# Reordering of routing, ranking and the first gather before the expert loop, with finer readiness signals and new PSUM bank assignments

A Trainium2 kernel in raw Bass, reviewed for correctness before it was run.

## The reference

~~~python
import math
import jax, jax.numpy as jnp
from jax import lax
import numpy as np
D_MODEL = 1024
BATCH = 1
SEQ = 256
DEPTH = 1
HEAD_DIM = 64
A_Q_HEADS = D_MODEL // HEAD_DIM
A_KV_HEADS = A_Q_HEADS // 4
A_HALF_WINDOW = 128
B_GROUPS = ((128, 1), (512, 4), (2048, 16))
B_HEADS_PER_GROUP = 4
B_N_HEADS = B_HEADS_PER_GROUP * len(B_GROUPS)
TOTAL_BIAS_HEADS = A_Q_HEADS + B_N_HEADS
N_BUCKETS = 32
MAX_DISTANCE = 1024
N_EXPERTS = 32
TOP_K = 4
D_FF = D_MODEL
SWIGLU_LIMIT = 7.0
SWIGLU_ALPHA = 1.702
EPS = 1e-5
NEG_INF = -1e30
A_Q_W = A_Q_HEADS * HEAD_DIM
A_KV_W = A_KV_HEADS * HEAD_DIM
B_QKV_W = B_N_HEADS * HEAD_DIM
B_OUT_W = B_HEADS_PER_GROUP * HEAD_DIM
IN_WIDTHS = (A_Q_W, A_KV_W, A_KV_W, B_QKV_W, B_QKV_W, B_QKV_W, D_MODEL, D_MODEL)
IN_WIDTH = sum(IN_WIDTHS)
kernel_name = "hybrid_gated_window_dilated_attn_moe"
def rmsnorm(x, g):
    xf = x.astype(jnp.float32)
    y = xf * lax.rsqrt(jnp.mean(xf * xf, axis=-1, keepdims=True) + EPS)
    return (y * g.astype(jnp.float32)).astype(x.dtype)
def t5_buckets(rel):
    half = N_BUCKETS // 2
    max_exact = half // 2
    ret = np.where(rel > 0, half, 0)
    n = np.abs(rel)
    large = max_exact + (np.log(np.maximum(n, 1) / max_exact)
                         / np.log(MAX_DISTANCE / max_exact) * (half - max_exact)).astype(np.int32)
    large = np.minimum(large, half - 1)
    return (ret + np.where(n < max_exact, n, large)).astype(np.int32)
def banded_attention(q, k, v, half_window, dilation, bias_table, sink, valid_len):
    n, L, hkv, g, dh = q.shape
    W = half_window
    nb = L // W
    qb = q.reshape(n, nb, W, hkv, g, dh)
    def band(t):
        tp = jnp.pad(t, ((0, 0), (W, W), (0, 0), (0, 0))).reshape(n, nb + 2, W, hkv, dh)
        return jnp.concatenate([tp[:, :-2], tp[:, 1:-1], tp[:, 2:]], axis=2)
    kb, vb = band(k), band(v)
    off = np.arange(3 * W)[None, :] - W - np.arange(W)[:, None]
    kpos = np.arange(nb)[:, None] * W + np.arange(3 * W)[None, :] - W
    mask = (np.abs(off) <= W)[None] & ((kpos >= 0) & (kpos < valid_len))[:, None, :]
    bias = bias_table[t5_buckets(off * dilation)].astype(jnp.float32)
    bias = jnp.transpose(bias, (2, 0, 1)).reshape(hkv, g, 1, W, 3 * W)
    s = jnp.einsum('nbqhgd,nbkhd->nhgbqk', qb, kb).astype(jnp.float32) * (dh ** -0.5) + bias
    s = jnp.where(mask, s, NEG_INF)
    m = jnp.max(s, axis=-1, keepdims=True)
    if sink is not None:
        sk = sink.astype(jnp.float32).reshape(hkv, g, 1, 1, 1)
        m = jnp.maximum(m, sk)
    p = jnp.exp(s - m)
    denom = jnp.sum(p, axis=-1, keepdims=True)
    if sink is not None:
        denom = denom + jnp.exp(sk - m)
    out = jnp.einsum('nhgbqk,nbkhd->nbqhgd', p / denom, vb.astype(jnp.float32)).astype(q.dtype)
    lse = (m + jnp.log(denom))[..., 0]
    return out.reshape(n, L, hkv, g, dh), lse.reshape(n, hkv, g, L)
def windowed_gqa(q, k, v, sinks, rel_bias):
    b, s = q.shape[:2]
    qg = q.reshape(b, s, A_KV_HEADS, A_Q_HEADS // A_KV_HEADS, HEAD_DIM)
    out, _ = banded_attention(qg, k, v, A_HALF_WINDOW, 1, rel_bias[:, :A_Q_HEADS], sinks, s)
    return out.reshape(b, s, A_Q_W)
def dilated_attention(q, k, v, rel_bias):
    b, s = q.shape[:2]
    H = B_HEADS_PER_GROUP
    outs, lses = [], []
    for gi, (window, dil) in enumerate(B_GROUPS):
        hw = window // (2 * dil)
        L = s // dil
        Lp = -(-L // hw) * hw
        def to_sub(t):
            t = t.reshape(b, L, dil, H, HEAD_DIM).transpose(0, 2, 1, 3, 4).reshape(b * dil, L, H, HEAD_DIM)
            return jnp.pad(t, ((0, 0), (0, Lp - L), (0, 0), (0, 0)))
        c0 = A_Q_HEADS + gi * H
        o, l = banded_attention(to_sub(q[:, :, gi])[:, :, :, None], to_sub(k[:, :, gi]), to_sub(v[:, :, gi]),
                                hw, dil, rel_bias[:, c0:c0 + H], None, L)
        o = o[:, :L, :, 0].reshape(b, dil, L, H, HEAD_DIM).transpose(0, 2, 1, 3, 4).reshape(b, s, H, HEAD_DIM)
        l = l[:, :, 0, :L].reshape(b, dil, H, L).transpose(0, 3, 1, 2).reshape(b, s, H)
        outs.append(o)
        lses.append(l)
    w = jax.nn.softmax(jnp.stack(lses, axis=0), axis=0)
    y = jnp.sum(w[..., None] * jnp.stack(outs, axis=0).astype(jnp.float32), axis=0)
    return y.astype(q.dtype).reshape(b, s, B_OUT_W)
def moe(h, router_w, router_b, w_gate, b_gate, w_up, b_up, w_down, b_down):
    b, s, d = h.shape
    hf = h.reshape(b * s, d)
    logits = (hf @ router_w + router_b).astype(jnp.float32)
    top_val, top_idx = lax.top_k(logits, TOP_K)
    probs = jax.nn.softmax(top_val, axis=-1)
    combine = jnp.sum(jax.nn.one_hot(top_idx, N_EXPERTS, dtype=jnp.float32) * probs[..., None], axis=1)
    y = jnp.zeros((b * s, d), jnp.float32)
    for e in range(N_EXPERTS):
        gate = jnp.minimum(hf @ w_gate[e] + b_gate[e], SWIGLU_LIMIT)
        up = jnp.clip(hf @ w_up[e] + b_up[e], -SWIGLU_LIMIT, SWIGLU_LIMIT)
        act = gate * jax.nn.sigmoid(SWIGLU_ALPHA * gate) * (up + 1.0)
        y = y + combine[:, e:e + 1] * (act @ w_down[e] + b_down[e])
    return y.astype(h.dtype).reshape(b, s, d)
def setup_inputs(seed: int = 0) -> dict:
    key = jax.random.key(seed)
    ks = jax.random.split(key, 20)
    nrm = jax.random.normal
    f32 = jnp.float32
    Ly = DEPTH
    return {
        "x": nrm(ks[0], (BATCH, SEQ, D_MODEL), f32),
        "norm_mix": 1.0 + 0.02 * nrm(ks[1], (Ly, D_MODEL), f32),
        "w_in": nrm(ks[2], (Ly, D_MODEL, IN_WIDTH), f32) * D_MODEL ** -0.5,
        "b_in": 0.02 * nrm(ks[3], (Ly, IN_WIDTH), f32),
        "sinks": 0.5 * nrm(ks[4], (Ly, A_Q_HEADS), f32),
        "rel_bias": 0.2 * nrm(ks[5], (N_BUCKETS, TOTAL_BIAS_HEADS), f32),
        "w_branch_a": nrm(ks[6], (Ly, A_Q_W, D_MODEL), f32) * A_Q_W ** -0.5,
        "w_branch_b": nrm(ks[7], (Ly, B_OUT_W, D_MODEL), f32) * B_OUT_W ** -0.5,
        "w_out": nrm(ks[8], (Ly, D_MODEL, D_MODEL), f32) * D_MODEL ** -0.5,
        "norm_ffn": 1.0 + 0.02 * nrm(ks[9], (Ly, D_MODEL), f32),
        "router_w": nrm(ks[10], (Ly, D_MODEL, N_EXPERTS), f32) * D_MODEL ** -0.5,
        "router_b": 0.01 * nrm(ks[11], (Ly, N_EXPERTS), f32),
        "w_gate": nrm(ks[12], (Ly, N_EXPERTS, D_MODEL, D_FF), f32) * D_MODEL ** -0.5,
        "b_gate": 0.01 * nrm(ks[13], (Ly, N_EXPERTS, D_FF), f32),
        "w_up": nrm(ks[14], (Ly, N_EXPERTS, D_MODEL, D_FF), f32) * D_MODEL ** -0.5,
        "b_up": 0.01 * nrm(ks[15], (Ly, N_EXPERTS, D_FF), f32),
        "w_down": nrm(ks[16], (Ly, N_EXPERTS, D_FF, D_MODEL), f32) * D_FF ** -0.5,
        "b_down": 0.01 * nrm(ks[17], (Ly, N_EXPERTS, D_MODEL), f32),
        "norm_final": 1.0 + 0.02 * nrm(ks[18], (D_MODEL,), f32),
    }
def reference(x, norm_mix, w_in, b_in, sinks, rel_bias, w_branch_a, w_branch_b, w_out,
              norm_ffn, router_w, router_b, w_gate, b_gate, w_up, b_up, w_down, b_down, norm_final):
    b, s, _ = x.shape
    split_points = [int(c) for c in np.cumsum(IN_WIDTHS)[:-1]]
    for layer in range(DEPTH):
        h = rmsnorm(x, norm_mix[layer])
        proj = h @ w_in[layer] + b_in[layer]
        qa, ka, va, qb, kb, vb, ga, gb = jnp.split(proj, split_points, axis=-1)
        ya = windowed_gqa(qa.reshape(b, s, A_Q_HEADS, HEAD_DIM),
                          ka.reshape(b, s, A_KV_HEADS, HEAD_DIM),
                          va.reshape(b, s, A_KV_HEADS, HEAD_DIM),
                          sinks[layer], rel_bias)
        grp = (b, s, len(B_GROUPS), B_HEADS_PER_GROUP, HEAD_DIM)
        yb = dilated_attention(qb.reshape(grp), kb.reshape(grp), vb.reshape(grp), rel_bias)
        merged = (jax.nn.sigmoid(ga) * (ya @ w_branch_a[layer])
                  + jax.nn.sigmoid(gb) * (yb @ w_branch_b[layer]))
        x = x + merged @ w_out[layer]
        h2 = rmsnorm(x, norm_ffn[layer])
        x = x + moe(h2, router_w[layer], router_b[layer], w_gate[layer], b_gate[layer],
                    w_up[layer], b_up[layer], w_down[layer], b_down[layer])
    return rmsnorm(x, norm_final)
_drawn_inputs = setup_inputs
def setup_inputs(seed=0):
    import zlib
    import numpy as np
    out = dict(_drawn_inputs(seed))
    spreads = {}
    factors = {'sinks': 64.0,
     'b_gate': 25.131,
     'b_up': 36.86,
     'b_down': 24.117,
     'norm_final': 24.43,
     'norm_mix': 2.826,
     'router_b': 4.802}
    for name, (base, spread) in spreads.items():
        noise = np.random.default_rng([zlib.crc32(name.encode()), seed]).standard_normal(out[name].shape)
        drawn = base * np.exp(spread * noise) if base else spread * noise
        out[name] = __import__('jax').numpy.asarray(drawn.astype(out[name].dtype))
    for name, factor in factors.items():
        out[name] = (out[name] * factor).astype(out[name].dtype)
    return out
~~~

## The kernel before

This version passed the check below.

Parts that the change does not touch are left out, as marked.

~~~python
from contextlib import ExitStack
import numpy as np
import concourse.bass as bass
from concourse import mybir
F32 = mybir.dt.float32
F32R = mybir.dt.float32r
I32 = mybir.dt.int32
ALU = mybir.AluOpType
ACT = mybir.ActivationFunctionType
AX = mybir.AxisListType
P = 128
BANK = 512
S, D = 256, 1024
TT = S // P
KC = D // P
DH = 64
QA, KVA = 16, 4
HB, NG = 4, 3
DILATION = (1, 4, 16)
B_HALF = 64
A_HALF = 128
NU = QA + HB * NG
BUCKETS, MAX_DISTANCE = 32, 1024
E, TOPK = 32, 4
CAP = 64
PASSES = S // CAP
FAR = 1000.0
LIMIT, ALPHA, EPS, NEG = 7.0, 1.702, 1e-5, -1e30
SCALE = DH ** -0.5
T_QA, T_KA, T_VA, T_QB, T_KB, T_VB, T_GA, T_GB, T_END = np.cumsum(
    [0, QA * DH, KVA * DH, KVA * DH, HB * NG * DH, HB * NG * DH, HB * NG * DH, D, D]) // P
IN_WIDTH = int(T_END) * P
SLOT = 2 * D
PIECE = SLOT // KC
_QA, _KA, _VA, _QB, _KB, _VB, _GA, _GB, _WB = (int(t) * P // PIECE for t in (
    T_QA, T_KA, T_VA, T_QB, T_KB, T_VB, T_GA, T_GB, T_END))
ORDER = [*range(_QB, _GA), *range(_KA, _QB), *range(_QA, _KA), *range(_GA, _WB)]
Q_B, K_B, V_B, K_A, V_A, Q_A, GATE_A, GATE_B, W_B = *(ORDER.index(p) for p in (_QB, _KB, _VB, _KA, _VA, _QA, _GA, _GB)), _WB
W_A = W_B + 1
W_OUT = W_A + D // PIECE
N_PIECES = W_OUT + D // PIECE
RAW, SPLIT = 3, 3
WARM = 12
PARTS = 2
HALF = KC // PARTS
LOADS = 3 * PARTS
RING = 5
PASS_LOADS = E * LOADS
PAIRS = E // 2
TURN_EXPERTS = 10
HEAD = 2
TURNS = (E - HEAD) // TURN_EXPERTS
TAIL = 3 * (E - 2)
MATRICES = [(e, j) for e in range(E - 2) for j in range(3)] + [
    (E - 2, 0), (E - 2, 1), (E - 1, 0), (E - 1, 1), (E - 2, 2), (E - 1, 2)]
OPENING = [0, 1, 2, HALF, HALF + 2, KC]
BY_PARTS = (E - 4, E - 3)
SPLITS = [2] * RING + [len(OPENING) - 1] * 2 + [2, 2, 2, 2]
EARLY = {2 * RING + 1: 0, 2 * RING + 2: 1, 2 * RING + 4: 2}
ROUNDS = 3 * TURN_EXPERTS // RING
assert 3 * TURN_EXPERTS % RING == 0 and HEAD + TURNS * TURN_EXPERTS == E and HEAD % 2 == 0
def t5_buckets(rel):
    half = BUCKETS // 2
    exact = half // 2
    n = np.abs(rel)
    large = exact + (np.log(np.maximum(n, 1) / exact) / np.log(MAX_DISTANCE / exact) * (half - exact)).astype(np.int32)
    return (np.where(rel > 0, half, 0) + np.where(n < exact, n, np.minimum(large, half - 1))).astype(np.int32)
def constants():
# ... lines 69 to 80 left out
def build(nc, io, out, scratch):
    def chunk(k):
        return slice(k * P, (k + 1) * P)
    def in_order(o):
# ... lines 85 to 91 left out
    B_PAIRS = 2 * NG
    N_PAIRS = B_PAIRS + QA // 2
    FIRST_SLOT = K_A
    MIXED = 2 + QA // 2
# ... lines 96 to 103 left out
    N_GATE = W_B - GATE_A
    ctx = ExitStack()
    def sem(name):
        return ctx.enter_context(nc.semaphore(name))
    def area(at):
        here = [at]
        def place(name, shape, dt=F32):
# ... lines 111 to 114 left out
    with ctx:
        psum = ctx.enter_context(nc.psum_tensor("psum", [P, 8 * BANK], F32))
# ... lines 117 to 142 left out
        PROBS = 4
# ... lines 144 to 260 left out
            "qkv_copied", "values_copied", "keys_done", "gate_copied"))
        scores_up, logits_done, exps_done, norm_done = (sem(n) for n in (
            "scores_up", "logits_done", "exps_done", "norm_done"))
        turned_up, turned_copied, weighed = (sem(n) for n in ("turned_up", "turned_copied", "weighed"))
        gates_done, mix_hi_done, mix_lo_done, branch_b_up, branch_b_done = (sem(n) for n in (
            "gates_done", "mix_hi_done", "mix_lo_done", "branch_b_up", "branch_b_done"))
        products_done, sum_done, merged_hi_done, merged_lo_done = (sem(n) for n in (
            "products_done", "sum_done", "merged_hi_done", "merged_lo_done"))
        moe_in, gain_in, h2_left, h2_right, h2T_up, h2T_left, h2T_right, logits_up, shift_done, exp_done = (sem(n) for n in (
            "moe_in", "gain_in", "h2_left", "h2_right", "h2T_up", "h2T_left", "h2T_right", "logits_up", "shift_done",
            "exp_done"))
        once_done = sem("once_done")
        router_done, above_done, edge_done, count_up = (sem(n) for n in (
            "router_done", "above_done", "edge_done", "count_up"))
        chosen_done, rank_up, passes_done, weight_done, weightT_up, weightT_done = (sem(n) for n in (
            "chosen_done", "rank_up", "passes_done", "weight_done", "weightT_up", "weightT_done"))
        place_in = [sem(f"place_in{i}") for i in range(RING)]
        parts_in = [sem(f"parts_in{i}") for i in range(len(BY_PARTS) * PARTS)]
        tail_in = [sem(f"tail_in{i}") for i in range(8)]
        last_in = [sem(f"last_in{i}") for i in range(2)]
        used = sem("used")
        first_used, early_in = sem("first_used"), [sem(f"early_in{i}") for i in range(len(EARLY))]
        xT_half, gu_half = sem("xT_half"), sem("gu_half")
        gather_half = sem("gather_half")
        pick_done, spread_done, gather_up, xT_done, spreadT_up, spreadT_done = (sem(n) for n in (
# ... lines 286 to 310 left out
                return m // 3 * LOADS + (0 if kind < 2 else 2 * PARTS) + of_expert
            return TAIL // 3 * LOADS + (0, 0, 2 * PARTS, 2 * PARTS, 4 * PARTS, 5 * PARTS)[m - TAIL] + of_expert
        PROJ, SCORE, TURN, PV = (0, 1), (2, 3), (4, 5), (6, 7)
        BRANCH_B, BRANCH_A = (2, 3, 1, 0), (2, 3)
        GU_BIAS, COLUMNS, TABLE = 4, 6, 7
        FIRST_BANKS = ((0, 6), (1, 7))
        def proj_out(p, k):
            if p < len(FIRST_BANKS):
                return bank(FIRST_BANKS[p][k])[:, 0:S]
            return bank(PROJ[p % 2])[:, k * S:(k + 1) * S]
        TABLE_PIECE = 2
        GU, GATHER, DOWN, Y = 0, 2, 3, 4
        LOGITS, RANKS, COUNT = (0, 1), (0, 2), 1
        def window(w, i, iq):
            return windows[:, w % 2, i, iq * P:iq * P + S]
        def mixed(j):
            return (mixB_hi[:, j, :], mixB_lo[:, j, :]) if j < 2 else (mixA_hi[:, j - 2, :], mixA_lo[:, j - 2, :])
        def mix_bank(j):
            return bank(PV[j % 2])[:, 0:S]
        @block.sync
        def _(sp):
            def load_piece(p):
                if p >= RAW:
                    sp.wait_ge(*split(p - RAW))
                dst = raw[:, raw_place(p), :]
# ... lines 336 to 369 left out
            def load_half(m, part):
                load(m, part * HALF, (part + 1) * HALF, place_in[m % RING])
            def load_rest(before, first):
                def free(m, part):
                    sp.wait_ge(used, before + released(m - RING, part))
# ... lines 375 to 444 left out
            for p in range(N_PIECES - 3, N_PIECES):
                load_piece(p)
            sp.wait_ge(piece_up, W_OUT)
            load_half(3, 1)
            sp.wait_ge(sum_done, W_OUT - W_A)
            load_half(1, 0)
            sp.wait_ge(*split(N_PIECES - 2))
            load_half(4, 0)
            sp.wait_ge(piece_up, W_OUT + 2)
            load_split_place(N_PIECES - 3)
            sp.wait_ge(piece_up, W_OUT + 3)
            load_split_place(N_PIECES - 2)
            sp.wait_ge(x2_up, TT)
            load_split_place(N_PIECES - 1)
            sp.wait_ge(*split(N_PIECES - 1))
            sp.wait_ge(h2_left, TT)
            sp.wait_ge(h2_right, TT)
            load_half(4, 1)
            sp.wait_ge(sumsq_done, TT + 1)
            sp.dma_start(down_bias[:, :], io["b_down"][0]).then_inc(down_bias_in, 16)
            load_rest(0, True)
            sp.wait_ge(passes_done, 1)
            n = sp.value_load(further[0:1, 0:1], min_val=0, max_val=PASSES - 1)
            with sp.If(n > 0):
                with sp.Fori(1, n + 1) as p:
# ... lines 470 to 495 left out
        def _(act):
            squared = [0]
            def root_of_sum(at, later=0):
                squared[0] += 1
                act.wait_ge(sumsq_done, squared[0] + later * TT)
# ... lines 501 to 516 left out
            for tt in range(TT):
                act.wait_ge(x_in[tt], 16)
                nc.scalar.activation(h[:, tt, :], x_sb[:, tt, :], ACT.Square,
                                     accum_out=stats[:, tt:tt + 1]).then_inc(sumsq_done, 1)
                root_of_sum(tt)
            act.wait_ge(columns_done, 1)
# ... lines 523 to 620 left out
            for tt in range(TT):
                act.wait_ge(h2_left, tt + 1)
                act.wait_ge(h2_right, tt + 1)
                nc.scalar.activation(squares[tt][:, :], h2[:, tt, :], ACT.Square,
                                     accum_out=stats[:, 8 + tt:9 + tt]).then_inc(sumsq_done, 1)
                act.wait_ge(h2T_up, 2 * tt + 1)
                nc.scalar.copy(h2T[tt][:, 0:KC // 2, :], bank(2 * tt).rearrange("p (c s) -> p c s", s=P)).then_inc(h2T_left, 1)
                root_of_sum(8 + tt)
            for tt in range(TT):
                act.wait_ge(shift_done, tt + 1)
                nc.scalar.activation(weights[:, tt, :], logits[:, tt, :], ACT.Exp,
                                     bias=few[:, tt:tt + 1]).then_inc(exp_done, 1)
            def copy_gathered(pair):
                for k in range(KC):
                    if k == 0:
                        act.wait_ge(gather_half, pair + 1)
                    if k == KC // 2:
                        act.wait_ge(gather_up, pair + 1)
                    at = k % (KC // 2) * 2 * CAP
                    last = nc.scalar.activation(xT[:, k, :], bank(DOWN if k < KC // 2 else GATHER)[:, at:at + 2 * CAP],
# ... lines 641 to 644 left out
            copy_gathered(0)
            act.wait_ge(passes_done, 1)
            n_passes = act.value_load(further[0:1, 0:1], min_val=0, max_val=PASSES - 1) + 1
            with act.Fori(0, n_passes) as p:
# ... lines 649 to 653 left out
                def copy_left(it):
                    act.wait_ge(gu_half, it + 1)
                    nc.scalar.copy(gu[:, 0:BANK].rearrange("p (c i) -> p i c", c=HALF), every(bank(GU))).then_inc(gu_left, 1)
                def sigmoids(it):
                    for half in range(2):
# ... lines 659 to 661 left out
                with act.Fori(0, PAIRS - 1) as t:
                    for odd in range(2):
# ... lines 664 to 670 left out
                        act.wait_ge(used, (it + 1) * LOADS)
                        nc.scalar.copy(y_half[:, :], bank(DOWN)).then_inc(y_copied, 1)
                pair = p * PAIRS + (PAIRS - 1)
                it = pair * 2
# ... lines 675 to 678 left out
                act.wait_ge(used, it * LOADS + 5 * PARTS)
                nc.scalar.copy(y_half[:, :], bank(DOWN)).then_inc(y_copied, 1)
                act.wait_ge(weightT_done, p + 1)
                nc.scalar.activation(once[:, :], once[:, :], ACT.Copy, scale=0.0).then_inc(once_done, 1)
                load_table(3, ACT.Sqrt)
                for tt in range(TT):
                    act.wait_ge(y_up, p * TT + (tt + 1))
                    nc.scalar.activation(gu[:, :], bank(Y + 2 * tt, 2), ACT.Square,
                                         accum_out=stats[:, 16 + tt:17 + tt]).then_inc(sumsq_done, 1)
                    root_of_sum(16 + tt, p)
                copy_gathered(pair + 1)
        @block.tensor
        def _(pe):
            mm, tr = nc.tensor.matmul, nc.tensor.transpose
            def mm3(o, a_hi, a_lo, b_hi, b_lo, first, last, **more):
                mm(o, a_hi, b_hi, start=first, stop=False, **more)
                mm(o, a_hi, b_lo, start=False, stop=False, **more)
# ... lines 696 to 711 left out
            def project(p):
# ... lines 713 to 724 left out
                if p < len(FIRST_BANKS):
                    def term(w, x, first, last, w_done=None, x_done=None):
                        for c in range(KC):
                            if w_done is not None and c % (KC // 2) == 0:
# ... lines 729 to 735 left out
                    if p == 0:
                        term(hi, hT_hi, True, False, first_hi, hT_hi_done)
                        term(hi, hT_lo, False, False, None, hT_lo_done)
                        term(lo, hT_hi, False, True, first_lo).then_inc(piece_up, 1)
                    else:
                        pe.wait_ge(hi_done, 1)
                        term(hi, hT_hi, True, False)
                        term(hi, hT_lo, False, False)
                        pe.wait_ge(*split(1))
                        term(lo, hT_hi, False, True).then_inc(piece_up, 1)
                    return
                for k in range(2):
# ... lines 748 to 802 left out
            for p in range(1, W_B):
                project(p)
                if p == TABLE_PIECE:
                    pe.wait_ge(table_in, 48)
                    pe.wait_ge(qkv_copied, len(FIRST_BANKS))
                    mm(bank(TABLE)[0:NU, :], rel_sb, onehot, start=True, stop=True).then_inc(table_up, 1)
                slot_no = p - FIRST_SLOT
                if 0 <= slot_no + 3 < N_PAIRS:
# ... lines 811 to 852 left out
                    pe.wait_ge(gu_rows_in, 32)
                    pe.wait_ge(turned_copied, 2 * N_PAIRS)
                    for c in range(KC):
                        last = tr(bank(GU_BIAS)[:, c * 2 * E:(c + 1) * 2 * E], gu_rows[:, c::KC], ident[0:2 * E, 0:2 * E])
                    last.then_inc(gu_bias_up, 1)
            def turn_tokens(tt):
                pe.wait_ge(h2_left, tt + 1)
                pe.wait_ge(h2_right, tt + 1)
                for c in range(KC):
                    last = tr(bank(2 * tt + c // 4)[:, (c % 4) * P:(c % 4 + 1) * P], h2[:, tt, chunk(c)], ident)
                    if c % 4 == 3:
                        last.then_inc(h2T_up, 1)
            def route(tt):
                for c in range(KC):
                    if c % 4 == 0:
                        pe.wait_ge((h2T_left, h2T_right)[c // 4], tt + 1)
                    last = mm(bank(LOGITS[tt])[:, 0:E], h2T[tt][:, c, :], router[:, c, :], start=c == 0, stop=c == KC - 1)
                last.then_inc(logits_up, 1)
            pe.wait_ge(gu_bias_done, 1)
            for m in range(N_PIECES - W_OUT):
                hi, lo = parts(W_OUT + m, 2)
                pe.wait_ge(merged_lo_done, m + 1)
                for tt in range(TT):
                    for k in range(2):
                        if W_OUT + m == N_PIECES - 1 and tt == 1 and k == 1:
                            turn_tokens(0)
                        c = 2 * m + k
                        r = slice(tt * P, (tt + 1) * P)
                        for nb in range(2):
                            cols = slice(nb * BANK, (nb + 1) * BANK)
                            last = mm3(bank(Y + 2 * tt + nb), mergedT_hi[:, c, r], mergedT_lo[:, c, r],
                                       hi[:, k, cols], lo[:, k, cols], c == 0, False, skip_group_check=True)
                    if W_OUT + m == N_PIECES - 1:
                        last.then_inc(x2_up, 1)
                if W_OUT + m < N_PIECES - 1:
                    last.then_inc(piece_up, 1)
            def return_tokens(tt, nb):
                mm(bank(Y + 2 * tt + nb).rearrange("p (i c) -> p c i", c=KC), ident,
                   h2[:, tt, :].rearrange("p (c i) -> p c i", c=KC)[:, :, nb * (P // 2):(nb + 1) * (P // 2)],
                   start=True, stop=False, skip_group_check=True)
            pe.wait_ge(square_in, 16)
            pe.wait_ge(router_done, 1)
            route(0)
            turn_tokens(1)
            return_tokens(0, 0)
            route(1)
            pe.wait_ge(chosen_done, 1)
            mm(bank(RANKS[0])[:, 0:E], tri, chosen[:, 0, :], start=True, stop=True).then_inc(rank_up, 1)
            mm(bank(RANKS[1])[:, 0:E], ones, chosen[:, 0, :], start=True, stop=False)
            return_tokens(0, 1)
            return_tokens(1, 0)
            pe.wait_ge(above_done, 2)
            mm(bank(RANKS[1])[:, 0:E], tri, above[:, 1, :], start=False, stop=False)
            pe.wait_ge(edge_done, 2)
            mm(bank(RANKS[1])[:, 0:E], tri, at_edge[:, 1, :], start=False, stop=True).then_inc(rank_up, 1)
            pe.wait_ge(chosen_done, 2)
            mm(bank(COUNT)[:, 0:E], ones, chosen[:, 0, :], start=True, stop=False)
            mm(bank(COUNT)[:, 0:E], ones, chosen[:, 1, :], start=False, stop=True).then_inc(count_up, 1)
            return_tokens(1, 1)
            def gather(pair):
                pe.wait_ge(pick_done, pair + 1)
                for c in range(KC):
                    o = bank(DOWN if c < KC // 2 else GATHER)[:, c % (KC // 2) * 2 * CAP:(c % (KC // 2) + 1) * 2 * CAP]
                    for tt in range(TT):
                        last = mm(o, h2[:, tt, chunk(c)], pick[:, tt, :], start=tt == 0, stop=tt == TT - 1)
                    if c == KC // 2 - 1:
                        last.then_inc(gather_half, 1)
                last.then_inc(gather_up, 1)
            def turn_spread(it):
                pe.wait_ge(spread_done, it + 1)
                for tt in range(TT):
# ... lines 924 to 949 left out
            def y_taken(it):
                pe.wait_ge(y_copied, it)
                pe.wait_ge(spreadT_done, it)
            def gate_up(p, it, odd, pair, m0, later, y_before, gathers, first=False):
                for h in range(PARTS):
                    if not odd:
# ... lines 956 to 990 left out
                for k in range(h * HALF, (h + 1) * HALF):
                    before_chunk(k)
                    for half in range(2):
                        done = mm(o[half * CAP:(half + 1) * CAP, :], values[:, k, :],
                                  down[:, k, half * BANK:(half + 1) * BANK], start=k == 0, stop=k == KC - 1)
                done.then_inc(used, 1)
            def step(p, e, m0, later, first=False, bias=False):
                it = p * E + e
                odd = m0 // 3 % 2
                pair = p * PAIRS + (e - odd) // 2 if isinstance(e, int) else (it - odd) // 2
                gate_up(p, it, odd, pair, m0, later, it, odd, first)
                turn_gate_up(it, 0)
                if not first:
                    y_taken(it)
                    add_to_tokens(0)
                turn_gate_up(it, 1)
                if not first:
                    add_to_tokens(1)
                if bias:
                    add_down_bias(p)
                if first:
                    pe.wait_ge(weightT_done, p + 1)
                def before_chunk(k):
                    if k == 0 and odd:
                        pe.wait_ge(xT_half, pair + 2)
                    if k == KC - 2:
                        if odd:
                            pe.wait_ge(xT_done, pair + 2)
                        turn_spread(it)
# ... lines 1020 to 1023 left out
            def last_two(p):
# ... lines 1025 to 1042 left out
                for h in range(PARTS):
                    pe.wait_ge(hidden_done, 2 * it + 2 + 2 * h // PARTS + 1)
                    if h < PARTS - 1:
                        pe.wait_ge(tail_in[6], 16 * (p + 1))
                        down_part(bank(GU), h, ring[(TAIL + 5) % RING], hidden, lambda k: None)
                        continue
                    y_taken(it + 1)
                    for tt in range(TT):
                        add_to_tokens(tt)
                    turn_spread(it + 1)
                    def halves(k):
                        c = k - h * HALF
                        if c % (HALF // 2) == 0:
                            pe.wait_ge(last_in[c // (HALF // 2)], 16 * (p + 1))
                    down_part(bank(GU), h, ring[(TAIL + 5) % RING], hidden, halves)
            gather(0)
            pe.wait_ge(passes_done, 1)
            n_passes = pe.value_load(further[0:1, 0:1], min_val=0, max_val=PASSES - 1) + 1
            with pe.Fori(0, n_passes) as p:
                for e in range(HEAD):
                    step(p, e, 3 * e, 0, first=e == 0)
                def turn(i, final=False):
                    for k in range(TURN_EXPERTS - 2 * final):
                        e = i * TURN_EXPERTS + (HEAD + k)
                        step(p, e, 3 * e if final else 3 * (HEAD + k), 0 if final else i * ROUNDS, bias=final and k == 0)
                    if final:
                        last_two(p)
                with pe.Fori(0, TURNS - 1) as i:
# ... lines 1071 to 1077 left out
        def _(dve):
            v = nc.vector
            done = [0]
            def step(ins):
                done[0] += 1
                ins.then_inc(vec, 1)
                dve.wait_ge(vec, done[0])
            def inverse_rms(at, n):
                dve.wait_ge(root_done, n)
                step(v.reciprocal(stats[:, at:at + 1], stats[:, at:at + 1]))
# ... lines 1088 to 1097 left out
            for tt in range(TT):
                inverse_rms(tt, tt + 1)
                v.tensor_scalar(h[:, tt, :], x_sb[:, tt, :], stats[:, tt:tt + 1], None, ALU.mult).then_inc(h_done, 1)
            dve.wait_ge(columns_up, 1)
            for t0, t1, scale in ((T_QA, T_KA, SCALE), (T_KA, T_QB, 1.0), (T_QB, T_KB, SCALE), (T_KB, T_END + KC, 1.0)):
# ... lines 1103 to 1123 left out
            def logits_of(w):
# ... lines 1125 to 1136 left out
                if w >= B_PAIRS:
                    step(last)
                    sk = sinks[:, head:head + 2].unsqueeze(2).to_broadcast([P, 2, 2])
                    v.tensor_tensor(more[:, w, :].rearrange("p (i q) -> p i q", i=2), sk,
                                    minus_peak[:, w, :].rearrange("p (i q) -> p i q", i=2), ALU.add).then_inc(logits_done, 1)
                elif w % NG == NG - 1:
                    step(last)
# ... lines 1144 to 1177 left out
            def copy_values(p):
# ... lines 1179 to 1182 left out
                v.tensor_tensor(dst, bank(PROJ[p % 2]).rearrange("p (k s) -> p k s", k=2),
                                value_bias[:, r0:r0 + PIECE].unsqueeze(1).to_broadcast([P, TT, PIECE]),
                                ALU.add).then_inc(values_copied, 1)
            for p in range(1, W_B + 1):
                slot_no = p - FIRST_SLOT
                if p == TABLE_PIECE + 1:
                    dve.wait_ge(table_up, 1)
                    v.tensor_tensor(table, table, bank(TABLE)[0:NU, :], ALU.add).then_inc(table_done, 1)
                if p == TABLE_PIECE + 2:
                    dve.wait_ge(sinks_in, 48)
# ... lines 1193 to 1209 left out
            for k in range(4):
# ... lines 1211 to 1214 left out
                g = gates[:, 1, 2 * k:2 * k + 2, :].rearrange("p f s -> p (f s)")
                v.tensor_tensor(g, g, bank(BRANCH_B[k]), ALU.mult).then_inc(branch_b_done, 1)
                if k % 2 == 1:
                    for j in mixes_after(N_PAIRS - 2 + k // 2):
# ... lines 1219 to 1221 left out
            for m in range(W_OUT - W_A):
# ... lines 1223 to 1225 left out
                g = gates[:, :, 2 * m:2 * m + 2, :].rearrange("p j f s -> p j (f s)")
                v.tensor_tensor(products[:, m % 2, :], g[:, 0, :], bank(BRANCH_A[m % 2]), ALU.mult).then_inc(products_done, 1)
                dve.wait_ge(products_done, m + 1)
                dve.wait_ge(branch_b_done, 4)
                v.tensor_tensor(products[:, m % 2, :], products[:, m % 2, :], g[:, 1, :], ALU.add).then_inc(sum_done, 1)
                dve.wait_ge(sum_done, m + 1)
                dve.wait_ge(merged_hi_done, m + 1)
                v.tensor_tensor(mergedT_lo[:, 2 * m:2 * m + 2, :].rearrange("p c s -> p (c s)"), products[:, m % 2, :],
                                mergedT_hi[:, 2 * m:2 * m + 2, :].bitcast(F32).rearrange("p c s -> p (c s)"),
                                ALU.subtract).then_inc(merged_lo_done, 1)
                split_lo(W_A + m + SPLIT)
            split_lo(N_PIECES - 1)
            dve.wait_ge(square_in, 16)
            v.memset(rank[:, :, :], FAR)
            for p in range(1, PASSES):
                v.memset(limits[:, p - 1:p], float(CAP * p))
            dve.wait_ge(moe_in, 48)
            v.tensor_tensor(router[:, :, :], router[:, :, :], gain_ffn[:, :].unsqueeze(2).to_broadcast([P, KC, E]),
                            ALU.mult).then_inc(router_done, 1)
            def copy_right(tt):
                dve.wait_ge(x2_up, tt + 1)
                for half, done_sem in enumerate((h2_left, h2_right)):
                    cols = slice(half * BANK, (half + 1) * BANK)
                    v.tensor_tensor(by_chunk(h2[:, tt, :], half), in_order(bank(Y + 2 * tt + half)),
                                    in_order(x_sb[:, tt, cols]), ALU.add).then_inc(done_sem, 1)
            def copy_turned_right(tt):
                dve.wait_ge(h2T_up, 2 * tt + 2)
                v.tensor_copy(h2T[tt][:, KC // 2:, :],
                              bank(2 * tt + 1).rearrange("p (c s) -> p c s", s=P)).then_inc(h2T_right, 1)
            def first_choice(tt):
                inverse_rms(8 + tt, TT + tt + 1)
                dve.wait_ge(logits_up, tt + 1)
                step(v.scalar_tensor_tensor(logits[:, tt, :], bank(LOGITS[tt])[:, 0:E], stats[:, 8 + tt:9 + tt],
                                            router_bias[:, :], ALU.mult, ALU.add))
                step(v.max(top8[:, tt, :], logits[:, tt, :]))
                fourth = top8[:, tt, TOPK - 1:TOPK]
                v.tensor_scalar(at_edge[:, tt, :], logits[:, tt, :], fourth, None, ALU.is_equal)
                v.tensor_scalar(above[:, tt, :], logits[:, tt, :], fourth, None, ALU.is_gt).then_inc(above_done, 1)
            def count_edge(tt):
                dve.wait_ge(above_done, tt + 1)
                step(v.tensor_reduce(few[:, 2 + tt:3 + tt], above[:, tt, :], AX.X, ALU.add))
                v.tensor_scalar(few[:, tt:tt + 1], top8[:, tt, 0:1], -1.0, None, ALU.mult).then_inc(shift_done, 1)
                step(v.tensor_tensor_scan(running[:, tt, :], ones[:, 0:E], at_edge[:, tt, :], few[:, 2 + tt:3 + tt],
                                          ALU.mult, ALU.add))
            def final_choice(tt):
                v.scalar_tensor_tensor(at_edge[:, tt, :], running[:, tt, :], float(TOPK), at_edge[:, tt, :],
                                       ALU.is_le, ALU.mult).then_inc(edge_done, 1)
                dve.wait_ge(edge_done, tt + 1)
                v.tensor_tensor(chosen[:, tt, :], above[:, tt, :], at_edge[:, tt, :], ALU.add).then_inc(chosen_done, 1)
                dve.wait_ge(chosen_done, tt + 1)
                step(v.tensor_scalar(running[:, tt, :], chosen[:, tt, :], -FAR, FAR, ALU.mult, ALU.add))
            def rank_of(tt):
                dve.wait_ge(rank_up, tt + 1)
                step(v.tensor_tensor(rank[:, tt, 0:E], running[:, tt, :], bank(RANKS[tt])[:, 0:E], ALU.add))
            copy_right(0)
            copy_turned_right(0)
            copy_right(1)
            first_choice(0)
            copy_turned_right(1)
            count_edge(0)
            final_choice(0)
            first_choice(1)
            count_edge(1)
            final_choice(1)
            for tt in range(TT):
                rank_of(tt)
            def build_pick(pair):
                for k in range(2):
                    for tt in range(TT):
                        last = v.tensor_scalar(pick[:, tt, k * CAP:(k + 1) * CAP], slots[:, 0:CAP],
                                               rank[:, tt, bass.ds(2 * pair + k, 1)], stats[:, 8 + tt:9 + tt],
                                               ALU.is_equal, ALU.mult)
                last.then_inc(pick_done, 1)
            def build_spread(it, e):
                for tt in range(TT):
                    last = v.tensor_scalar(spread[:, tt, :], slots, rank[:, tt, bass.ds(it, 1)],
                                           weights[:, tt, bass.ds(e, 1)], ALU.is_equal, ALU.mult)
                last.then_inc(spread_done, 1)
            build_pick(0)
            for p in range(1, PASSES):
                step(v.tensor_scalar(rank[:, :, p * E:(p + 1) * E], rank[:, :, 0:E], float(-CAP * p), None, ALU.add))
            dve.wait_ge(exp_done, TT)
            step(v.tensor_tensor(weights[:, :, :], weights[:, :, :], chosen[:, :, :], ALU.mult))
            step(v.tensor_reduce(few[:, 4:4 + TT], weights[:, :, :], AX.X, ALU.add))
            step(v.reciprocal(few[:, 4:4 + TT], few[:, 4:4 + TT]))
            v.tensor_tensor(weights[:, :, :], weights[:, :, :], few[:, 4:4 + TT].unsqueeze(2).to_broadcast([P, TT, E]),
                            ALU.mult).then_inc(weight_done, 1)
            dve.wait_ge(weight_done, 1)
            dve.wait_ge(count_up, 1)
            step(v.tensor_reduce(few[0:1, 8:9], bank(COUNT)[0:1, 0:E], AX.X, ALU.max))
            step(v.tensor_scalar(few[0:1, 9:8 + PASSES], limits[0:1, :], few[0:1, 8:9], None, ALU.is_lt))
            step(v.tensor_reduce(few[0:1, 12:13], few[0:1, 9:8 + PASSES], AX.X, ALU.add))
            v.tensor_copy(further[:, :], few[0:1, 12:13]).then_inc(passes_done, 1)
            dve.wait_ge(passes_done, 1)
            n_passes = dve.value_load(further[0:1, 0:1], min_val=0, max_val=PASSES - 1) + 1
            with dve.Fori(0, n_passes) as p:
                def swiglu(it, e, gate_up_used, product):
                    dve.wait_ge(used, gate_up_used)
                    v.tensor_copy(gu[:, BANK:D].rearrange("p (c i) -> p i c", c=HALF), every(bank(GU + 1))).then_inc(gu_right, 1)
                    for half in range(2):
                        f = slice(half * KC // 2, (half + 1) * KC // 2)
                        n = 2 * it + half + 1
                        dve.wait_ge(guT_up, n)
                        v.tensor_tensor(guT[:, f, :, :].rearrange("p c j s -> p (c j) s"),
                                        bank(GU + half).rearrange("p (k s) -> p k s", s=CAP),
                                        gu_bias[:, bass.ds(e, 1), f, :].rearrange("p o c j -> p (o c j)").unsqueeze(2)
                                        .to_broadcast([P, KC, CAP]), ALU.add).then_inc(guT_done, 1)
                        dve.wait_ge(guT_done, n)
                        v.tensor_scalar(gate_c[:, f, :], gate_c[:, f, :], LIMIT, None, ALU.min).then_inc(gate_done, 1)
                        v.tensor_scalar(hidden[:, f, :], hidden[:, f, :], -LIMIT, LIMIT, ALU.max,
                                        ALU.min).then_inc(up_done, 1)
                        dve.wait_ge(up_done, n)
                        dve.wait_ge(gate_done, n)
                        v.scalar_tensor_tensor(hidden[:, f, :], hidden[:, f, :], 1.0, gate_c[:, f, :], ALU.add,
                                               ALU.mult).then_inc(gated_done, 1)
                        dve.wait_ge(gated_done, n)
                        dve.wait_ge(sig_done, n)
                        v.tensor_tensor(product[:, f, :], hidden[:, f, :], sig[:, f, :], ALU.mult).then_inc(hidden_done, 1)
                def copy_spread(it):
                    dve.wait_ge(spreadT_up, it + 1)
                    v.tensor_copy(spreadT[:, :], bank(GATHER)[:, 0:S]).then_inc(spreadT_done, 1)
                with dve.Fori(0, PAIRS - 1) as t:
                    for odd in range(2):
                        pair = p * PAIRS + t
                        it, e = pair * 2 + odd, t * 2 + odd
                        if not odd:
                            dve.wait_ge(gather_up, pair + 1)
                            build_pick(pair + 1)
                        swiglu(it, e, it * LOADS + 2 * PARTS, hidden)
# ... lines 1355 to 1357 left out
                it = pair * 2
                dve.wait_ge(gather_up, pair + 1)
                build_pick(pair + 1)
                swiglu(it, E - 2, it * LOADS + 2 * PARTS, hidden_ahead)
# ... lines 1362 to 1369 left out
            for tt in range(TT):
                inverse_rms(16 + tt, n_passes * TT + (TT + tt + 1))
                v.scalar_tensor_tensor(result[:, tt, :], bank(Y + 2 * tt, 2), stats[:, 16 + tt:17 + tt], gain_final[:, :],
                                       ALU.mult, ALU.mult).then_inc(result_done, 1)
INPUTS = ["x", "norm_mix", "w_in", "b_in", "sinks", "rel_bias", "w_branch_a", "w_branch_b", "w_out", "norm_ffn",
          "router_w", "router_b", "w_gate", "b_gate", "w_up", "b_up", "w_down", "b_down", "norm_final"]
def kernel(**inputs):
# ... lines 1377 to 1382 left out
    for name, a in given.items():
        arrays[f"in_{name}"] = a
        io[name] = nc.dram_tensor(f"in_{name}", a.shape, mybir.dt.from_np(a.dtype), kind="ExternalInput").ap()
    out = nc.dram_tensor("out", (1, S, D), F32, kind="ExternalOutput").ap()
    scratch = nc.dram_tensor("bias_table", (NU, 2 * S), F32, kind="Internal").ap()
# ... lines 1388 to 1391 left out
~~~

## The change

The change shortens the stretch between the output projection and the first expert. The first token tile's ranks are computed inside the second tile's routing, its pick matrix is built early, and half of its share of the first gather runs while the vector engine chooses experts for the second tile. Two of the four `return_tokens` copies move into the first expert step, and the pass count is computed before the weights are normalised. To free banks 2 and 3 for the split gather, ranks and counts move to banks 0 and 1; `x2_up` now counts single banks and the opening weight loads go chunk by chunk.

~~~diff
--- before.py
+++ after.py
@@ -52,9 +52,9 @@
 TURNS = (E - HEAD) // TURN_EXPERTS
 TAIL = 3 * (E - 2)
 MATRICES = [(e, j) for e in range(E - 2) for j in range(3)] + [
     (E - 2, 0), (E - 2, 1), (E - 1, 0), (E - 1, 1), (E - 2, 2), (E - 1, 2)]
-OPENING = [0, 1, 2, HALF, HALF + 2, KC]
+OPENING = [*range(KC + 1)]
 BY_PARTS = (E - 4, E - 3)
 SPLITS = [2] * RING + [len(OPENING) - 1] * 2 + [2, 2, 2, 2]
 EARLY = {2 * RING + 1: 0, 2 * RING + 2: 1, 2 * RING + 4: 2}
 ROUNDS = 3 * TURN_EXPERTS // RING
@@ -269,8 +269,9 @@
         moe_in, gain_in, h2_left, h2_right, h2T_up, h2T_left, h2T_right, logits_up, shift_done, exp_done = (sem(n) for n in (
             "moe_in", "gain_in", "h2_left", "h2_right", "h2T_up", "h2T_left", "h2T_right", "logits_up", "shift_done",
             "exp_done"))
         once_done = sem("once_done")
+        pick_first = sem("pick_first")
         router_done, above_done, edge_done, count_up = (sem(n) for n in (
             "router_done", "above_done", "edge_done", "count_up"))
         chosen_done, rank_up, passes_done, weight_done, weightT_up, weightT_done = (sem(n) for n in (
             "chosen_done", "rank_up", "passes_done", "weight_done", "weightT_up", "weightT_done"))
@@ -319,9 +320,9 @@
                 return bank(FIRST_BANKS[p][k])[:, 0:S]
             return bank(PROJ[p % 2])[:, k * S:(k + 1) * S]
         TABLE_PIECE = 2
         GU, GATHER, DOWN, Y = 0, 2, 3, 4
-        LOGITS, RANKS, COUNT = (0, 1), (0, 2), 1
+        LOGITS, RANKS, COUNT = (0, 1), (0, 1), 0
         def window(w, i, iq):
             return windows[:, w % 2, i, iq * P:iq * P + S]
         def mixed(j):
             return (mixB_hi[:, j, :], mixB_lo[:, j, :]) if j < 2 else (mixA_hi[:, j - 2, :], mixA_lo[:, j - 2, :])
@@ -453,9 +454,9 @@
             sp.wait_ge(piece_up, W_OUT + 2)
             load_split_place(N_PIECES - 3)
             sp.wait_ge(piece_up, W_OUT + 3)
             load_split_place(N_PIECES - 2)
-            sp.wait_ge(x2_up, TT)
+            sp.wait_ge(x2_up, 2 * TT)
             load_split_place(N_PIECES - 1)
             sp.wait_ge(*split(N_PIECES - 1))
             sp.wait_ge(h2_left, TT)
             sp.wait_ge(h2_right, TT)
@@ -861,12 +862,14 @@
                 for c in range(KC):
                     last = tr(bank(2 * tt + c // 4)[:, (c % 4) * P:(c % 4 + 1) * P], h2[:, tt, chunk(c)], ident)
                     if c % 4 == 3:
                         last.then_inc(h2T_up, 1)
-            def route(tt):
+            def route(tt, within=None):
                 for c in range(KC):
                     if c % 4 == 0:
                         pe.wait_ge((h2T_left, h2T_right)[c // 4], tt + 1)
+                    if within is not None and c == KC - 2:
+                        within()
                     last = mm(bank(LOGITS[tt])[:, 0:E], h2T[tt][:, c, :], router[:, c, :], start=c == 0, stop=c == KC - 1)
                 last.then_inc(logits_up, 1)
             pe.wait_ge(gu_bias_done, 1)
             for m in range(N_PIECES - W_OUT):
@@ -881,35 +884,46 @@
                         for nb in range(2):
                             cols = slice(nb * BANK, (nb + 1) * BANK)
                             last = mm3(bank(Y + 2 * tt + nb), mergedT_hi[:, c, r], mergedT_lo[:, c, r],
                                        hi[:, k, cols], lo[:, k, cols], c == 0, False, skip_group_check=True)
-                    if W_OUT + m == N_PIECES - 1:
-                        last.then_inc(x2_up, 1)
+                            if c == KC - 1:
+                                last.then_inc(x2_up, 1)
                 if W_OUT + m < N_PIECES - 1:
                     last.then_inc(piece_up, 1)
             def return_tokens(tt, nb):
                 mm(bank(Y + 2 * tt + nb).rearrange("p (i c) -> p c i", c=KC), ident,
                    h2[:, tt, :].rearrange("p (c i) -> p c i", c=KC)[:, :, nb * (P // 2):(nb + 1) * (P // 2)],
                    start=True, stop=False, skip_group_check=True)
+            def gather_first(tt, half):
+                for c in range(half * KC // 2, (half + 1) * KC // 2):
+                    at = c % (KC // 2) * 2 * CAP
+                    last = mm(bank((DOWN, GATHER)[half])[:, at:at + 2 * CAP], h2[:, tt, chunk(c)], pick[:, tt, :],
+                              start=tt == 0 and c % (KC // 2) == 0, stop=tt == TT - 1, skip_group_check=True)
+                return last
+            def rank_first():
+                pe.wait_ge(chosen_done, 1)
+                mm(bank(RANKS[0])[:, 0:E], tri, chosen[:, 0, :], start=True, stop=True).then_inc(rank_up, 1)
             pe.wait_ge(square_in, 16)
             pe.wait_ge(router_done, 1)
             route(0)
             turn_tokens(1)
             return_tokens(0, 0)
-            route(1)
-            pe.wait_ge(chosen_done, 1)
-            mm(bank(RANKS[0])[:, 0:E], tri, chosen[:, 0, :], start=True, stop=True).then_inc(rank_up, 1)
+            route(1, rank_first)
+            pe.wait_ge(pick_first, 1)
+            gather_first(0, 0)
+            return_tokens(0, 1)
             mm(bank(RANKS[1])[:, 0:E], ones, chosen[:, 0, :], start=True, stop=False)
-            return_tokens(0, 1)
-            return_tokens(1, 0)
             pe.wait_ge(above_done, 2)
             mm(bank(RANKS[1])[:, 0:E], tri, above[:, 1, :], start=False, stop=False)
             pe.wait_ge(edge_done, 2)
             mm(bank(RANKS[1])[:, 0:E], tri, at_edge[:, 1, :], start=False, stop=True).then_inc(rank_up, 1)
             pe.wait_ge(chosen_done, 2)
             mm(bank(COUNT)[:, 0:E], ones, chosen[:, 0, :], start=True, stop=False)
             mm(bank(COUNT)[:, 0:E], ones, chosen[:, 1, :], start=False, stop=True).then_inc(count_up, 1)
-            return_tokens(1, 1)
+            gather_first(0, 1)
+            pe.wait_ge(pick_done, 1)
+            gather_first(1, 0).then_inc(gather_half, 1)
+            gather_first(1, 1).then_inc(gather_up, 1)
             def gather(pair):
                 pe.wait_ge(pick_done, pair + 1)
                 for c in range(KC):
                     o = bank(DOWN if c < KC // 2 else GATHER)[:, c % (KC // 2) * 2 * CAP:(c % (KC // 2) + 1) * 2 * CAP]
@@ -999,13 +1013,17 @@
                 odd = m0 // 3 % 2
                 pair = p * PAIRS + (e - odd) // 2 if isinstance(e, int) else (it - odd) // 2
                 gate_up(p, it, odd, pair, m0, later, it, odd, first)
                 turn_gate_up(it, 0)
-                if not first:
+                if first:
+                    return_tokens(1, 0)
+                else:
                     y_taken(it)
                     add_to_tokens(0)
                 turn_gate_up(it, 1)
-                if not first:
+                if first:
+                    return_tokens(1, 1)
+                else:
                     add_to_tokens(1)
                 if bias:
                     add_down_bias(p)
                 if first:
@@ -1054,9 +1072,8 @@
                         c = k - h * HALF
                         if c % (HALF // 2) == 0:
                             pe.wait_ge(last_in[c // (HALF // 2)], 16 * (p + 1))
                     down_part(bank(GU), h, ring[(TAIL + 5) % RING], hidden, halves)
-            gather(0)
             pe.wait_ge(passes_done, 1)
             n_passes = pe.value_load(further[0:1, 0:1], min_val=0, max_val=PASSES - 1) + 1
             with pe.Fori(0, n_passes) as p:
                 for e in range(HEAD):
@@ -1242,10 +1259,10 @@
             dve.wait_ge(moe_in, 48)
             v.tensor_tensor(router[:, :, :], router[:, :, :], gain_ffn[:, :].unsqueeze(2).to_broadcast([P, KC, E]),
                             ALU.mult).then_inc(router_done, 1)
             def copy_right(tt):
-                dve.wait_ge(x2_up, tt + 1)
                 for half, done_sem in enumerate((h2_left, h2_right)):
+                    dve.wait_ge(x2_up, 2 * tt + half + 1)
                     cols = slice(half * BANK, (half + 1) * BANK)
                     v.tensor_tensor(by_chunk(h2[:, tt, :], half), in_order(bank(Y + 2 * tt + half)),
                                     in_order(x_sb[:, tt, cols]), ALU.add).then_inc(done_sem, 1)
             def copy_turned_right(tt):
@@ -1283,26 +1300,35 @@
             first_choice(0)
             copy_turned_right(1)
             count_edge(0)
             final_choice(0)
+            def pick_of(pair, tt):
+                for k in range(2):
+                    last = v.tensor_scalar(pick[:, tt, k * CAP:(k + 1) * CAP], slots[:, 0:CAP],
+                                           rank[:, tt, bass.ds(2 * pair + k, 1)], stats[:, 8 + tt:9 + tt],
+                                           ALU.is_equal, ALU.mult)
+                return last
+            def build_pick(pair):
+                for tt in range(TT):
+                    last = pick_of(pair, tt)
+                last.then_inc(pick_done, 1)
+            rank_of(0)
+            pick_of(0, 0).then_inc(pick_first, 1)
             first_choice(1)
             count_edge(1)
             final_choice(1)
-            for tt in range(TT):
-                rank_of(tt)
-            def build_pick(pair):
-                for k in range(2):
-                    for tt in range(TT):
-                        last = v.tensor_scalar(pick[:, tt, k * CAP:(k + 1) * CAP], slots[:, 0:CAP],
-                                               rank[:, tt, bass.ds(2 * pair + k, 1)], stats[:, 8 + tt:9 + tt],
-                                               ALU.is_equal, ALU.mult)
-                last.then_inc(pick_done, 1)
+            rank_of(1)
+            pick_of(0, 1).then_inc(pick_done, 1)
             def build_spread(it, e):
                 for tt in range(TT):
                     last = v.tensor_scalar(spread[:, tt, :], slots, rank[:, tt, bass.ds(it, 1)],
                                            weights[:, tt, bass.ds(e, 1)], ALU.is_equal, ALU.mult)
                 last.then_inc(spread_done, 1)
-            build_pick(0)
+            dve.wait_ge(count_up, 1)
+            step(v.tensor_reduce(few[0:1, 8:9], bank(COUNT)[0:1, 0:E], AX.X, ALU.max))
+            step(v.tensor_scalar(few[0:1, 9:8 + PASSES], limits[0:1, :], few[0:1, 8:9], None, ALU.is_lt))
+            step(v.tensor_reduce(few[0:1, 12:13], few[0:1, 9:8 + PASSES], AX.X, ALU.add))
+            v.tensor_copy(further[:, :], few[0:1, 12:13]).then_inc(passes_done, 1)
             for p in range(1, PASSES):
                 step(v.tensor_scalar(rank[:, :, p * E:(p + 1) * E], rank[:, :, 0:E], float(-CAP * p), None, ALU.add))
             dve.wait_ge(exp_done, TT)
             step(v.tensor_tensor(weights[:, :, :], weights[:, :, :], chosen[:, :, :], ALU.mult))
@@ -1310,13 +1336,8 @@
             step(v.reciprocal(few[:, 4:4 + TT], few[:, 4:4 + TT]))
             v.tensor_tensor(weights[:, :, :], weights[:, :, :], few[:, 4:4 + TT].unsqueeze(2).to_broadcast([P, TT, E]),
                             ALU.mult).then_inc(weight_done, 1)
             dve.wait_ge(weight_done, 1)
-            dve.wait_ge(count_up, 1)
-            step(v.tensor_reduce(few[0:1, 8:9], bank(COUNT)[0:1, 0:E], AX.X, ALU.max))
-            step(v.tensor_scalar(few[0:1, 9:8 + PASSES], limits[0:1, :], few[0:1, 8:9], None, ALU.is_lt))
-            step(v.tensor_reduce(few[0:1, 12:13], few[0:1, 9:8 + PASSES], AX.X, ALU.add))
-            v.tensor_copy(further[:, :], few[0:1, 12:13]).then_inc(passes_done, 1)
             dve.wait_ge(passes_done, 1)
             n_passes = dve.value_load(further[0:1, 0:1], min_val=0, max_val=PASSES - 1) + 1
             with dve.Fori(0, n_passes) as p:
                 def swiglu(it, e, gate_up_used, product):
~~~

## The check

The check is the build for the chip, then a run in the instruction-level simulator with its race detector on. The run must end, and the outputs must be finite and agree with the reference within bounds. The ways it can end:

A. it passes
B. a data race: two accesses to the same memory (SBUF, PSUM or DRAM) that nothing orders, a PSUM bank conflict among them
C. a semaphore race: a wait that different increments can meet, or an increment or clear that is not ordered with a wait and can change what the wait sees
D. deadlock or hang: instructions wait on each other for ever, whether the build finds the cycle, the simulator stops, or the run times out
E. NaN or inf turns up in an output or on the way
F. wrong values: finite, but they differ from the reference by more than the check allows
G. a read of memory that was never written or still holds another tile's data, or an access out of bounds
H. the build refuses the kernel: no space, an operand or instruction that the hardware rules do not allow, or a check of the builder such as low-precision accumulation
I. the chip stops the program with an error

## The review, before the run

**Least trusted: bank 1, now shared by `LOGITS[1]` and `RANKS[1]`.**
- `LOGITS, RANKS, COUNT = (0, 1), (0, 1), 0` puts the second tile's logits and ranks in the same columns, `bank(1)[:, 0:E]`.
- PE order is `route(1, rank_first)`, `pe.wait_ge(pick_first, 1)`, `gather_first(0, 0)`, `return_tokens(0, 1)`, then `mm(bank(RANKS[1])[:, 0:E], ones, chosen[:, 0, :], start=True, stop=False)`. `pe.wait_ge(above_done, 2)` comes only after that matmul.
- DVE order is `rank_of(0)`, `pick_of(0, 0).then_inc(pick_first, 1)`, then `first_choice(1)`. Its `scalar_tensor_tensor` reads `bank(LOGITS[1])[:, 0:E]` after `logits_up >= 2`.
- `pick_first` is therefore raised before the logits read. The other PE waits up to that point (`h2T_left`, `h2T_right`, `chosen_done >= 1`) also precede it on DVE.
- `logits_up` orders the read after routing, but nothing orders the rank matmul after the read.
- Four gather matmuls and one 512-column return probably delay PE long enough for values to survive, but time is not an ordering. The Trainium skill's PSUM page also asks for a guard by bank and quadrant.
- The old code used bank 2 for `RANKS[1]`, already released by `h2T_left >= 2`. It wrote bank 1 as `COUNT` only after `chosen_done >= 2`. The new assignment needs the `above_done >= 2` wait before the first rank matmul.

**Other banks**
- Bank 0: `RANKS[0]` is written after `chosen_done >= 1`, so logits 0 have been read. `COUNT` is written after `chosen_done >= 2`, past `rank_of(0)`. Both are safe.
- Banks 2 and 3: `route(1)` waits for both `h2T_left` and `h2T_right` to reach 2 before `gather_first` writes. Safe.
- Banks 0 and 1 are reused by the loop after `passes_done`, which follows `rank_of(1)` and the count reduction on DVE. Safe.
- Bank 5 in `return_tokens(0, 1)`: its reader raised `h2_right`, awaited by `turn_tokens(0)`. Banks 6 and 7 are released by `turn_tokens(1)`. Safe.

**Accumulation bits.** `gather_first` sets `start` only for chunk 0 or 4 of tile 0. The PSUM page says such a matmul clears the bits of the whole 2 KiB bank in the quadrants written. The other three chunks then overwrite and tile 1 accumulates.

**Counts**
- `x2_up` gets four increments, at `c == KC - 1` for two tiles and two halves. `copy_right` waits for 1 to 4 and SP for `2 * TT` = 4.
- `turn_tokens(0)`, inside the last projection piece, needs `x2_up` 1 and 2, both issued earlier.
- `rank_up` reaches 1 in `rank_first` and 2 after the second tile's group.
- `pick_done`, `gather_half` and `gather_up` each get their first increment exactly once, so `pair + 1` waits still match.

**Deadlock.** `rank_first` waits inside `route(1)` for `final_choice(0)`, which needs from PE nothing later than `logits_up >= 1` and `h2T_up >= 4`. Both are issued before, so there is no cycle.

**SBUF.** `pick[:, 0, :]` is read while `pick[:, 1, :]` is written, which is disjoint. The next `build_pick` waits for `gather_up`.

**Later passes.** `step(..., first=e == 0)` runs in every trip of `pe.Fori(0, n_passes)`. A second pass would run `return_tokens(1, 0)` and `return_tokens(1, 1)` again with `start=True`, wiping tile 1's sums. Average load is 256·4/32 = 32 per expert against `CAP = 64`, so one pass is likely and this probably stays latent.

**Opening loads.** Eight single-chunk pieces replace five. `SPLITS` uses `len(OPENING) - 1`, and no new piece crosses `HALF`. The consumers are not shown but appear to be driven by the list.

Chances: A 5%, B 84%, C 2%, D 2%, E 1%, F 3%, G 1%, H 1%, I 1%.

Forecast: B.

## The result

The version failed with a data race.

~~~text
PsumBankConflict: PSUM bank conflict (core 0): DVE READ(psum) and the earlier PE WRITE(psum) both use PSUM bank 1, partitions 0-31, and nothing orders them: the earlier instruction is PE instruction #1742 and engine DVE is only synchronized with PE instructions through #1736. Two engines may not access one 2048-byte PSUM bank within the same 32-partition quadrant at the same time, reads included and whether or not their bytes overlap (here partitions 0-127 on PE and 0-127 on DVE): the bank is one single-ported RAM per partition and the hardware does not arbitrate. On trn2 the NEFF runs to completion and NRT reports TRAINIUM_NC_ERROR_TYPE_PSUM_COLLISION (NRT_EXEC_COMPLETED_WITH_ERR, code 1004), a colliding read can return corrupted data and a colliding Activation or DVE write is mostly dropped; measured for every pairing of a PE write, an Activation read or write and a DVE read or write in one block, clean across quadrants and across banks. Order the two with a semaphore wait, or put them on different banks. (neuron-cc's scheduler fences such pairs, in a pass concourse does not run; Tile serializes the accesses to each PSUM bank.)
Prior Instruction I-3435 :  PE Matmult out=[dt.float32@psum_set+512:[[4096, 128], [1, 32]]] in=[dt.float32@chosen_84_set:[[64, 128], [1, 32]], dt.float32@square_sb_67_set+256:[[512, 128], [1, 128]]] start_tensor_calc=True stop_tensor_calc=False tile_size=(128, 128) tile_position=(0, 0) 
Current Instruction I-6235 : DVE TensorScalarPtr wait:S[logits_up]>=2 out=[dt.float32@logits_89_set+32:[[64, 128], [1, 32]]] in=[dt.float32@psum_set+512:[[4096, 128], [1, 32]], dt.float32@stats_69_set+9:[[32, 128], [1, 1]], dt.float32@router_bias_92_set:[[32, 128], [1, 32]]] op0=AluOpType.mult reverse0=False op1=AluOpType.add reverse1=False apply_transpose=False is_tensor_scalar_addr=False is_scalar_tensor_tensor=True is_tensor_tensor_scan=False negate_second_output=False  update:S[vec]++1
~~~

## The repair

A later version passed the same check. Against the failing version:

~~~diff
--- before.py
+++ after.py
@@ -905,20 +905,20 @@
             pe.wait_ge(square_in, 16)
             pe.wait_ge(router_done, 1)
             route(0)
             turn_tokens(1)
             return_tokens(0, 0)
             route(1, rank_first)
             pe.wait_ge(pick_first, 1)
             gather_first(0, 0)
             return_tokens(0, 1)
+            pe.wait_ge(above_done, 2)
             mm(bank(RANKS[1])[:, 0:E], ones, chosen[:, 0, :], start=True, stop=False)
-            pe.wait_ge(above_done, 2)
             mm(bank(RANKS[1])[:, 0:E], tri, above[:, 1, :], start=False, stop=False)
             pe.wait_ge(edge_done, 2)
             mm(bank(RANKS[1])[:, 0:E], tri, at_edge[:, 1, :], start=False, stop=True).then_inc(rank_up, 1)
             pe.wait_ge(chosen_done, 2)
             mm(bank(COUNT)[:, 0:E], ones, chosen[:, 0, :], start=True, stop=False)
             mm(bank(COUNT)[:, 0:E], ones, chosen[:, 1, :], start=False, stop=True).then_inc(count_up, 1)
             gather_first(0, 1)
             pe.wait_ge(pick_done, 1)
             gather_first(1, 0).then_inc(gather_half, 1)
~~~

## Why

**The two instructions.** `LOGITS, RANKS, COUNT = (0, 1), (0, 1), 0` puts the second tile's logits and its ranks in the same place, `bank(1)[:, 0:E]`. The tool's earlier instruction writes `psum_set+512`, which is bank 1, from `chosen`, with `start_tensor_calc=True stop_tensor_calc=False`. That is `mm(bank(RANKS[1])[:, 0:E], ones, chosen[:, 0, :], start=True, stop=False)`. The other instruction reads the same columns, writes `logits` at +32 and uses `stats` column 9. That is the `scalar_tensor_tensor` of `first_choice(1)`.

**What orders them.** The read waits for `logits_up` to reach 2, which the last matmul of `route(1)` raises. That orders the read after routing. The reverse edge, from the read to the rank matmul, is missing. Before that matmul PE has waited for `chosen_done >= 1`, `pick_first >= 1` and both `h2T` semaphores at 2. On DVE the increments of `h2T_right`, `chosen_done` and `pick_first` come before the read: `copy_turned_right(1)`, `final_choice(0)` and `pick_of(0, 0).then_inc(pick_first, 1)` stand ahead of `first_choice(1)`. ACT raises `h2T_left`, which says nothing about the read. The wait that would help, `pe.wait_ge(above_done, 2)`, stands one line too late.

**The numbers in the message.** After the last matmul of `route(1)`, PE issues four matmuls in `gather_first(0, 0)`, one in `return_tokens(0, 1)`, and then the rank matmul. The rank matmul is the sixth, and 1736 + 6 = 1742. This matches "PE instruction #1742" and "only synchronized with PE instructions through #1736".

**Why the earlier version passed.** It had `RANKS = (0, 2)`. Bank 2 had been released by `h2T_left >= 2` inside `route(1)`. Bank 1 was next written as `COUNT`, after `chosen_done >= 2`, which follows the logits read. The ones-matmul could safely stand before the `above_done` wait there. By reading, the new bank number alone would break the old order too, because `chosen_done >= 1` also precedes `first_choice(1)`; that was not run.

**The repair.** It moves one line, `pe.wait_ge(above_done, 2)`, above the ones-matmul. `above_done` reaches 2 at the last instruction of `first_choice(1)`. That instruction comes after the logits read, whose `step` made DVE wait on `vec` for its completion. The read is therefore finished before PE writes bank 1. This adds the missing edge, so it is a cure and does not merely quiet the check. It creates no cycle, because what DVE waits for up to that point, including `rank_up >= 1`, `logits_up >= 2` and the root from ACT, needs no later PE work.

No other line of the repair differs. The split gather, the finer `x2_up` counts, the moved `return_tokens` and the opening loads are unchanged in the version that passed.

**Not settled.** The stop does not show whether the logits actually held rank data in that run. The tool calls the PE write "earlier", so they may have. The repair also leaves `return_tokens(1, 0)` and `return_tokens(1, 1)` inside the pass loop with `start=True`. That this version passed suggests that the check took no second pass.

## On a chip

Yes, it could do harm. The tool message and the Trainium skill's PSUM page say that a PE write and a VectorE read overlapping in one bank and quadrant raise `PSUM_COLLISION` and can return wrong data. By the code, a rank matmul that finishes before the read would overwrite the second tile's logits with counts and upset its choice of experts.

## The review in hindsight

The review was right. It listed the PE waits before the `RANKS[1]` ones-matmul, placed their increments against `first_choice(1)`, and found that `pick_first` is raised before the logits read. It counted `h2T_left` among DVE's increments, though ACT raises it; that does not alter the finding. "nothing orders the rank matmul after the read" is the pair the tool named, and the wait it asked for is the repair.

One sentence was weaker: "probably delay PE long enough for values to survive". No timing was worked out, and DVE also has a root wait and a reciprocal before the read. The tool recorded the PE write as the earlier access, so the run gave that guess no support. It did not change the forecast.

## What to carry to other kernels

When a PSUM bank is reassigned, list the last reader of its previous contents on each engine and find the wait that puts the new writer after that reader. A semaphore the same reader engine raises earlier in its program does not count. Check the first matmul of an accumulation group in particular, since a wait placed before the second one protects nothing already written. A few matmuls in between are a delay and not an ordering.
